# A change to a kernel

A Trainium2 kernel in raw Bass for eight cores. Each change is traced through the code before it is run; then its result is given, and at the end why.

## The reference

~~~python
import jax, jax.numpy as jnp
from jax import lax
import numpy as np
D_MODEL = 1024
BATCH = 8
SEQ = 2048
DEPTH = 1
DEC_BATCH = 128
DEC_SEQ = 8
PAST_LEN = 16384
PAGE_SIZE = 128
MIX_WIDTH = D_MODEL
GM_WIDTH = MIX_WIDTH // 2
ML_WIDTH = MIX_WIDTH - GM_WIDTH
GM_HEADS = 4
GM_HEAD_DIM = GM_WIDTH // GM_HEADS
ML_HEADS = 4
ML_HEAD_DIM = ML_WIDTH // ML_HEADS
CHUNK = 128
ML_CHUNK = 128
D_FF = 4 * D_MODEL
PLE_DIM = 256
EPS = 1e-6
SPLITS = (GM_WIDTH, 2 * GM_WIDTH, 2 * GM_WIDTH + ML_WIDTH, 2 * GM_WIDTH + 2 * ML_WIDTH,
          2 * GM_WIDTH + 3 * ML_WIDTH, 2 * GM_WIDTH + 4 * ML_WIDTH, 2 * GM_WIDTH + 4 * ML_WIDTH + ML_HEADS)
IN_COLS = 2 * GM_WIDTH + 4 * ML_WIDTH + 2 * ML_HEADS
kernel_name = "hymba_gmlp_mlstm_decoder_step"
def rmsnorm(x, g):
    xf = x.astype(jnp.float32)
    y = xf * lax.rsqrt(jnp.mean(xf * xf, axis=-1, keepdims=True) + EPS)
    return (y * g.astype(jnp.float32)).astype(x.dtype)
def layernorm(x, g, b):
    xf = x.astype(jnp.float32)
    mu = jnp.mean(xf, axis=-1, keepdims=True)
    var = jnp.mean(jnp.square(xf - mu), axis=-1, keepdims=True)
    y = (xf - mu) * lax.rsqrt(var + EPS)
    return (y * g.astype(jnp.float32) + b.astype(jnp.float32)).astype(x.dtype)
def _gmlp_mix(u, vn, w_s, b_s, L):
    B, T, _ = vn.shape
    n = T // L
    vh = vn.reshape(B, n, L, GM_HEADS, GM_HEAD_DIM)
    w = w_s[:, :L, :L]
    w = jnp.where(jnp.tril(jnp.ones((L, L), dtype=bool)), w, jnp.zeros_like(w))
    s = jnp.einsum('htj,bnjhd->bnthd', w, vh) + jnp.transpose(b_s[:, :L])[None, None, :, :, None]
    return u * s.reshape(B, T, GM_WIDTH)
def _mlstm_chunk(carry, inp):
    C, n, m = carry
    q, k, v, ig, lf = inp
    L = q.shape[2]
    b = jnp.cumsum(lf, axis=-1)
    g = b + m[..., None]
    D = b[..., :, None] - b[..., None, :] + ig[..., None, :]
    D = jnp.where(jnp.tril(jnp.ones((L, L), dtype=bool)), D, -jnp.inf)
    m_t = jnp.maximum(g, jnp.max(D, axis=-1))
    w_intra = jnp.exp(D - m_t[..., None])
    w_inter = jnp.exp(g - m_t)
    s = jnp.einsum('bhtd,bhsd->bhts', q, k) * w_intra
    num = jnp.einsum('bhts,bhse->bhte', s, v) + w_inter[..., None] * jnp.einsum('bhtd,bhde->bhte', q, C)
    den = jnp.sum(s, axis=-1) + w_inter * jnp.einsum('bhtd,bhd->bht', q, n)
    h = num / jnp.maximum(jnp.abs(den), jnp.exp(-m_t))[..., None]
    m_new = m_t[..., -1]
    w_end = jnp.exp(D[..., -1, :] - m_new[..., None])
    dec = jnp.exp(g[..., -1] - m_new)
    C_new = dec[..., None, None] * C + jnp.einsum('bhs,bhsd,bhse->bhde', w_end, k, v)
    n_new = dec[..., None] * n + jnp.einsum('bhs,bhsd->bhd', w_end, k)
    return (C_new, n_new, m_new), h
def _mlstm(q, k, v, ig, lf, state, L):
    B, T, _ = q.shape
    n = T // L
    def to_chunks(a):
        return a.astype(jnp.float32).reshape(B, n, L, ML_HEADS, ML_HEAD_DIM).transpose(1, 0, 3, 2, 4)
    def gate_chunks(a):
        return a.reshape(B, n, L, ML_HEADS).transpose(1, 0, 3, 2)
    xs = (to_chunks(q), to_chunks(k) * (ML_HEAD_DIM ** -0.5), to_chunks(v), gate_chunks(ig), gate_chunks(lf))
    state, h = lax.scan(_mlstm_chunk, state, xs)
    h = h.transpose(1, 0, 3, 2, 4).reshape(B, T, ML_WIDTH)
    return h, state
def _layer(h, pe, state, gm_len, ml_len, norm_mix, w_in, gm_ln_g, gm_ln_b, gm_ws, gm_bs,
           ml_b_i, ml_b_f, ml_norm, w_out, norm_ffn, w_up, w_down, norm_ple, w_ple_gate, w_ple_proj):
    B, T, _ = h.shape
    a = rmsnorm(h, norm_mix)
    z = a @ w_in
    u, vg, q, k, vm, o, zi, zf = jnp.split(z, SPLITS, axis=-1)
    u = jax.nn.gelu(u)
    vg = layernorm(jax.nn.gelu(vg), gm_ln_g, gm_ln_b)
    y_gm = _gmlp_mix(u, vg, gm_ws, gm_bs, gm_len)
    ig = (zi + ml_b_i).astype(jnp.float32)
    lf = jax.nn.log_sigmoid((zf + ml_b_f).astype(jnp.float32))
    hm, state = _mlstm(q, k, vm, ig, lf, state, ml_len)
    hm = rmsnorm(hm.reshape(B, T, ML_HEADS, ML_HEAD_DIM), ml_norm.reshape(ML_HEADS, ML_HEAD_DIM))
    y_ml = jax.nn.sigmoid(o) * hm.reshape(B, T, ML_WIDTH).astype(o.dtype)
    h = h + jnp.concatenate([y_gm, y_ml], axis=-1) @ w_out
    f = rmsnorm(h, norm_ffn) @ w_up
    h = h + jnp.square(jax.nn.relu(f)) @ w_down
    gate = jax.nn.sigmoid(rmsnorm(h, norm_ple) @ w_ple_gate)
    h = h + gate * (pe @ w_ple_proj)
    return h, state, vg
def setup_inputs(seed: int = 0) -> dict:
    key = jax.random.key(seed)
    ks = jax.random.split(key, 32)
    f32 = jnp.float32
    def nrm(k, shape, scale):
        return jax.random.normal(k, shape, f32) * scale
    def gain(k, shape):
        return 1.0 + 0.05 * jax.random.normal(k, shape, f32)
    f_bias = jnp.linspace(3.0, 6.0, ML_HEADS, dtype=f32)[None, :] + 0.1 * jax.random.normal(ks[11], (DEPTH, ML_HEADS), f32)
    return {
        "x_prompt": nrm(ks[0], (BATCH, SEQ, D_MODEL), 1.0),
        "x_sample": nrm(ks[1], (DEC_BATCH, DEC_SEQ, D_MODEL), 1.0),
        "p_prompt": nrm(ks[2], (DEPTH, BATCH, SEQ, PLE_DIM), 1.0),
        "p_sample": nrm(ks[3], (DEPTH, DEC_BATCH, DEC_SEQ, PLE_DIM), 1.0),
        "state_C": nrm(ks[4], (DEPTH, DEC_BATCH, ML_HEADS, ML_HEAD_DIM, ML_HEAD_DIM), 0.1),
        "state_n": jnp.abs(nrm(ks[5], (DEPTH, DEC_BATCH, ML_HEADS, ML_HEAD_DIM), 0.1)),
        "state_m": nrm(ks[6], (DEPTH, DEC_BATCH, ML_HEADS), 1.0),
        "norm_mix": gain(ks[7], (DEPTH, D_MODEL)),
        "w_in": nrm(ks[8], (DEPTH, D_MODEL, IN_COLS), D_MODEL ** -0.5),
        "gm_ln_g": gain(ks[9], (DEPTH, GM_WIDTH)),
        "gm_ln_b": nrm(ks[10], (DEPTH, GM_WIDTH), 0.02),
        "gm_ws": nrm(ks[12], (DEPTH, GM_HEADS, CHUNK, CHUNK), 0.5 * CHUNK ** -0.5),
        "gm_bs": gain(ks[13], (DEPTH, GM_HEADS, CHUNK)),
        "ml_b_i": nrm(ks[14], (DEPTH, ML_HEADS), 0.1),
        "ml_b_f": f_bias,
        "ml_norm": gain(ks[15], (DEPTH, ML_WIDTH)),
        "w_out": nrm(ks[16], (DEPTH, MIX_WIDTH, D_MODEL), MIX_WIDTH ** -0.5),
        "norm_ffn": gain(ks[17], (DEPTH, D_MODEL)),
        "w_up": nrm(ks[18], (DEPTH, D_MODEL, D_FF), D_MODEL ** -0.5),
        "w_down": nrm(ks[19], (DEPTH, D_FF, D_MODEL), D_FF ** -0.5),
        "norm_ple": gain(ks[20], (DEPTH, D_MODEL)),
        "w_ple_gate": nrm(ks[21], (DEPTH, D_MODEL, D_MODEL), D_MODEL ** -0.5),
        "w_ple_proj": nrm(ks[22], (DEPTH, PLE_DIM, D_MODEL), PLE_DIM ** -0.5),
        "norm_final": gain(ks[23], (D_MODEL,)),
    }
def reference(x_prompt, x_sample, p_prompt, p_sample, state_C, state_n, state_m,
              norm_mix, w_in, gm_ln_g, gm_ln_b, gm_ws, gm_bs, ml_b_i, ml_b_f, ml_norm,
              w_out, norm_ffn, w_up, w_down, norm_ple, w_ple_gate, w_ple_proj, norm_final):
    hp, hs = x_prompt, x_sample
    B = x_prompt.shape[0]
    Cp, Np, Mp, Vp, Cs, Ns, Ms, Vs = [], [], [], [], [], [], [], []
    for l in range(DEPTH):
        w = (norm_mix[l], w_in[l], gm_ln_g[l], gm_ln_b[l], gm_ws[l], gm_bs[l], ml_b_i[l], ml_b_f[l],
             ml_norm[l], w_out[l], norm_ffn[l], w_up[l], w_down[l], norm_ple[l], w_ple_gate[l], w_ple_proj[l])
        st0 = (jnp.zeros((B, ML_HEADS, ML_HEAD_DIM, ML_HEAD_DIM), jnp.float32),
               jnp.zeros((B, ML_HEADS, ML_HEAD_DIM), jnp.float32),
               jnp.zeros((B, ML_HEADS), jnp.float32))
        hp, (c, n, m), vg = _layer(hp, p_prompt[l], st0, CHUNK, ML_CHUNK, *w)
        Cp.append(c); Np.append(n); Mp.append(m); Vp.append(vg[:, -CHUNK:])
        sts = (state_C[l].astype(jnp.float32), state_n[l].astype(jnp.float32), state_m[l].astype(jnp.float32))
        hs, (c, n, m), vg = _layer(hs, p_sample[l], sts, DEC_SEQ, DEC_SEQ, *w)
        Cs.append(c); Ns.append(n); Ms.append(m); Vs.append(vg)
    y_prompt = rmsnorm(hp, norm_final)
    y_sample = rmsnorm(hs, norm_final)
    return (y_prompt, y_sample, jnp.stack(Cp), jnp.stack(Np), jnp.stack(Mp), jnp.stack(Vp),
            jnp.stack(Cs), jnp.stack(Ns), jnp.stack(Ms), jnp.stack(Vs))
~~~

## The kernel

This version passes the check below. Parts that the changes do not touch are left out, as marked.

~~~python
import numpy as np
import concourse.bass as bass
import concourse.mybir as mybir
from concourse.bass_utils import run_bass_kernel_spmd
F32 = mybir.dt.float32
BF16 = mybir.dt.bfloat16
AF = mybir.ActivationFunctionType
ALU = mybir.AluOpType
AX = mybir.AxisListType
EPOCH = 30000
NDMASEM = 12
BIG = 30000.0
EPS = 1e-6
NCORES = 8
def _dsize(dt):
    return mybir.dt.size(dt)
def _nelem(ap):
    n = 1
    for (_s, c) in list(ap.ap)[1:]:
        n *= c
    return n
# ... lines 22 to 31 left out
class Sched:
# ... lines 33 to 35 left out
    DMA_RATE = 330e3
# ... lines 37 to 101 left out
        eng = op.eng if op.kind == "op" else "dma"
# ... lines 103 to 142 left out
    def _record(self, kind, eng, a, b, kw, cost, reads, writes, table=None, nbytes=0, after=()):
        o = Op()
        o.idx = len(self.ops)
        o.kind, o.eng, o.a, o.b, o.kw, o.cost, o.table, o.nbytes = kind, eng, a, b, kw, cost, table, nbytes
# ... lines 147 to 153 left out
    def op(self, eng, fn, reads, writes, cost, table=None):
        return self._record("op", eng, fn, None, None, cost, reads, writes, table)
    def dma(self, out, in_, eng="sp", after=(), **kw):
        nb = 1
        for (_s, c) in list(in_.ap):
            nb *= c
        nb *= max(_dsize(in_.dtype), _dsize(out.dtype))
        return self._record("dma", eng, out, in_, kw, 0.95 if eng == "pool" else 0.08, [in_], [out], None, nb, after)
    def mm(self, out, pairs, start=True, stop=True):
        n = len(pairs)
        ins_ = []
        for (l, r) in pairs:
            ins_ += [l, r]
        def fn(e):
            ins = None
            for i, (l, r) in enumerate(pairs):
                ins = e.matmul(out, l, r, start=(start and i == 0), stop=(stop and i == n - 1))
            return ins
# ... lines 172 to 177 stand in the diff
        ops = self.ops
        for o in ops:
            o.succs = []
            o.npred = len(o.preds)
# ... lines 182 to 192 left out
        sp_free = 0.0
        table = None
        left = len(ops)
        while left:
# ... lines 197 to 214 left out
            cost = o.cost
            if o.table is not None and o.table != table:
                cost += self.TABLE_COST
                table = o.table
            o.start = t
            free[e] = t + cost
            if o.kind == "dma":
                slow = o.nbytes / self.DMA_RATE
                if e == "pool":
                    dma_free = max(dma_free, t + cost) + slow
                    o.fin = dma_free + 2.0
                else:
                    sp_free = max(sp_free, t + cost) + slow * 1.6
                    dma_free = max(dma_free, t + cost) + slow
                    o.fin = sp_free + 2.0
            else:
                o.fin = t + cost
            order.append(o)
            left -= 1
            for s in o.succs:
# ... lines 235 to 252 left out
    def _sem(self, key):
        s = self.sems.get(key)
        if s is None:
            cm = self.nc.semaphore("s_" + "_".join(str(k) for k in key))
# ... lines 257 to 281 left out
    def _emit_waits(self, eng, toks):
        for t in toks:
# ... lines 284 to 288 left out
            self.prog[eng].append(lambda e, sem=sem, val=val: e.wait_ge(sem, val))
    def _emit(self, o):
        eng = o.eng
        deps = [self.ops[p].tok for p, wait in o.preds.items() if wait]
        if o.kind == "op":
# ... lines 294 to 301 left out
            self.prog[eng].append(lambda e, fn=o.a, sem=sem: fn(e).then_inc(sem, 1))
# ... lines 303 to 319 left out
    def finish(self):
# ... lines 321 to 325 left out
        with nc.Block() as block:
            @block.tensor
            def _(e):
# ... lines 329 to 331 left out
            def _(e):
# ... lines 333 to 335 left out
            def _(e):
# ... lines 337 to 339 left out
            def _(e):
# ... lines 341 to 343 left out
            def _(e):
# ... lines 345 to 349 left out
DM = 1024
INC = 3080
DFF = 4096
PLE = 256
# ... lines 354 to 359 stand in the diff
CR_EH, CR_ONE, CR_FIRST, CR_KEEP, CR_N = 0, 512, 640, 768, 896
GN_MIX, GN_FFN, GN_PLE, GN_BS = 0, 8, 16, 24
TABLES.update({AF.Gelu_apprx_tanh: "g", AF.Tanh: "g", AF.Exp: "e", AF.Ln: "e"})
def build():
    nc = bass.Bass("TRN2", target_bir_lowering=False)
    def din(name, shape):
        return nc.dram_tensor(name, shape, F32, kind="ExternalInput").ap()
    def dout(name, shape):
        return nc.dram_tensor(name, shape, F32, kind="ExternalOutput").ap()
# ... lines 369 to 373 left out
    w_pg = din("w_pg", [DM, DM]); w_pp = din("w_pp", [PLE, DM])
    gains = din("gains", [128, 32]); rowv = din("rowv", [RV_N]); nfin = din("nfin", [DM]); mlg = din("mlg", [512])
    wsg = din("wsg", [8, 128, 128])
    cmat = din("cmat", [5, 128, 128]); csm = din("csm", [128, 16])
    crow = din("crow", [4, CR_N]); gatb = din("gatb", [4, 2])
    y_p = dout("y_p", [2048, DM]); y_s = dout("y_s", [128, DM])
    o_Cp = dout("o_Cp", [4, 128, 128]); o_Np = dout("o_Np", [4, 128]); o_Mp = dout("o_Mp", [1, 4])
    o_Vp = dout("o_Vp", [128, 512])
# ... lines 382 to 387 stand in the diff
    with ExitStack() as st:
        def aps(*xs_):
            return [x for x in xs_ if not isinstance(x, (int, float)) and x is not None]
        def act(out, in_, func, bias=None, scale=None, accum=None):
            kw = {}
            cost = 0.19 + _nelem(in_) * 0.00083
            if bias is not None:
                kw["bias"] = bias
                cost += 0.0 if isinstance(bias, (int, float)) else 0.09
            if scale is not None:
                kw["scale"] = scale
                cost += 0.0 if isinstance(scale, (int, float)) else 0.09
            if accum is not None:
                kw["accum_out"] = accum
                cost += 0.19
            return S.op("act", lambda e: e.activation(out=out, in_=in_, func=func, **kw),
                        aps(in_, bias, scale), aps(out, accum), cost, TABLES.get(func))
        def vcost(eng, out, ins, two=True, fast=False):
# ... lines 406 to 416 left out
        def tt(eng, out, in0, in1, op):
            c = vcost(eng, out, [in0, in1])
            if op == ALU.pow:
                c = 0.45 + 0.14 * _nelem(out)
            return S.op(eng, lambda e: e.tensor_tensor(out=out, in0=in0, in1=in1, op=op), [in0, in1], [out], c)
        def ts(eng, out, in0, s1, op0, s2=None, op1=None):
            kw = {}
            if op1 is not None:
                kw["op1"] = op1
            return S.op(eng, lambda e: e.tensor_scalar(out=out, in0=in0, scalar1=s1, scalar2=s2, op0=op0, **kw),
                        aps(in0, s1, s2), [out], vcost(eng, out, [in0], False, True) + 0.05)
# ... lines 428 to 431 left out
        def cp(eng, out, in_):
            if eng == "act":
                return act(out, in_, AF.Copy)
            return S.op(eng, lambda e: e.tensor_copy(out=out, in_=in_), [in_], [out],
                        vcost(eng, out, [in_], False, True))
# ... lines 437 to 449 left out
        PB = [st.enter_context(nc.psum_tensor(f"pb{i}", [128, 512], F32)) for i in range(8)]
        PBB = [p.bitcast(BF16) for p in PB]
        class Arena:
            def __init__(self, off, end):
                self.off, self.end = off, end
            def _take(self, nbytes):
                o = self.off
                self.off += (nbytes + 3) // 4 * 4
                assert self.off <= self.end, ("arena overflow", self.off, self.end)
                return o
            def f32(self, n, shape=None, **kw):
                o = self._take(n * 4) // 4
                v = AR[:, o:o + n]
                return v if shape is None else v.rearrange(shape, **kw)
            def bf(self, n, shape=None, **kw):
                o = self._take(n * 2) // 2
                v = ARB[:, o:o + n]
                return v if shape is None else v.rearrange(shape, **kw)
        class Banks:
# ... lines 469 to 471 left out
            def next(self):
                b = self.ids[self.i % len(self.ids)]
                self.i += 1
                return b
        Z = Arena(0, SB_BYTES)
        IDB = Z.bf(128)
        GN = Z.f32(32)
        CS = Z.f32(16)
        NEGH = Z.f32(8)
        SM2 = Z.f32(17 * 16, "p (t n) -> p t n", t=17)
        DECB = Z.f32(64, "p (h j) -> p h j", h=4)
        NCOL = Z.f32(64, "p (h j) -> p h j", h=4)
        KTOKS = Z.bf(512, "p (h d) -> p h d", h=4)
        VWS = Z.bf(4 * 130, "p (h e) -> p h e", h=4)
# ... lines 486 to 503 stand in the diff
        YML = A.bf(512)
# ... lines 505 to 515 stand in the diff
        KT = [A.bf(512, "p (h t) -> p h t", h=4) for _ in range(2)]
# ... lines 517 to 530 stand in the diff
        DG4 = A.f32(4)
        MLGH = A.f32(512)
        RV = A.f32(RV_N)
        NSM = 4
# ... lines 535 to 557 stand in the diff
        A3 = C.bf(DM)
# ... lines 559 to 568 stand in the diff
        THC = [W2.f32(512) for _ in range(3)]
        JK = W2.bf(DM)
        NOUT = W2.f32(64, "p (h j) -> p h j", h=4)
        KMK = [W2.bf(4 * 128, "p (j d) -> p j d", j=4) for _ in range(2)]
        CSF = [W2.f32(4 * 129, "p (j e) -> p j e", j=4) for _ in range(2)]
        def load_cast(dst_bf, src_dram, after=()):
            S.dma(dst_bf, src_dram, eng="pool", after=after)
        def small(d, off, n):
            return SMALL[:, d, off:off + n]
        def rstd_from_ss(tmp, ss, n, inv_d, out):
            ts("pool", tmp, ss, inv_d, ALU.mult, EPS, ALU.add)
            tt("pool", out, tmp, NEGH[:, 0:n], ALU.pow)
        def norm_T(ss, rs, tmp, hsrc, a_bf, aT_dst, goff, bank):
            memset("pool", ss, 0.0)
# ... lines 583 to 597 stand in the diff
        GROUPS = [TILES[g:g + GN_T] for g in range(0, 17, GN_T)]
        for k, grp in enumerate(GROUPS):
            for j, t in enumerate(grp):
                t["k"], t["j"], t["gs"] = k, j, gscr[t["g"] * 128:(t["g"] + 1) * 128, :]
        T_A = 20.0
        T_TILE = 31.0
        T_C = T_A + T_TILE * 17 + 65.0
        T_CT = 19.0
        events = []
        S.prio = 0.0
# ... lines 608 to 613 left out
        w_up_v = w_up.rearrange("(k p) n -> p k n", p=128)
        for gi_, (c0, n) in enumerate(((0, 512), (512, 512), (2560, 512), (1024, 512), (1536, 512), (2048, 512),
                                       (3072, 8))):
            S.prio = 1.0 + gi_
            load_cast(WIN[:, :, c0:c0 + n], w_in_v[:, :, c0:c0 + n])
        def setup2():
            first = [o for o in S.ops if o.eng == "pe"][:1]
# ... lines 621 to 627 stand in the diff
                cp("dve", MTB[ty], MTF[:, ty, :])
            S.dma(RV, rowv.partition_broadcast(128), after=first)
            S.dma(MLGH, mlg.partition_broadcast(128), after=first)
            ts("dve", MLGH, MLGH, 0.5, ALU.mult)
            S.dma(T01, cmat[CM_01:CM_01 + 2].rearrange("k p n -> p k n"), after=first)
            S.dma(CS, csm, after=first)
# ... lines 634 to 649 left out
        bP = Banks([1, 2])
# ... lines 651 to 653 left out
        bUp = Banks([6, 7])
        def hv(bx, by, h):
            b_ = PB[bx] if h % 2 == 0 else PB[by]
# ... lines 657 to 666 stand in the diff
            at = AT[d2]
            lhs = [at[:, kc, :] for kc in range(8)]
            def proj(col0, n, bank):
                ps = PB[bank][:, 0:n]
# ... lines 671 to 700 stand in the diff
            stt("dve", AA, pz[0:4, 0:128], GB[0:4, 0:1], BP, ALU.add, ALU.add)
            if ty == 0:
                scan(MX, AA, AA, MRUN[0:4, :], ALU.max, ALU.max)
                act(WI, MX, AF.Exp, bias=MRUN[0:4, :], scale=-1.0)
                tt("dve", EM, BP, MX, ALU.subtract)
                act(EM, EM, AF.Exp)
# ... lines 707 to 713 stand in the diff
                v3 = lambda r: r.rearrange("p (j t) -> p j t", t=8)
                tt("dve", v3(EM)[:, :, 0], v3(AA)[:, :, 0], SMT[0:4, :], ALU.max)
                tt("dve", v3(EM)[:, :, 1:8], v3(AA)[:, :, 1:8], v3(AA)[:, :, 1:8], ALU.max)
                scan(MX, CR[0:4, CR_KEEP:CR_KEEP + 128], EM, 0.0, ALU.add, ALU.max)
                tt("dve", v3(WI), SMT[0:4, :].unsqueeze(2).to_broadcast([4, 16, 8]), v3(MX), ALU.subtract)
                tt("dve", EM, BP, MX, ALU.subtract)
                tt("dve", v3(WE), v3(AA), v3(MX)[:, :, 7:8].to_broadcast([4, 16, 8]), ALU.subtract)
                for r in (WI, EM, WE):
# ... lines 722 to 754 stand in the diff
            bnstats(st6, VN_)
            bnaggr(mv, st6)
            rstd_from_ss(ltmp, mv[:, 1:2], 1, 1.0, lrs)
            ts("dve", VN_, VN_, mv[:, 0:1], ALU.subtract, lrs, ALU.mult)
            tt("pool", VN_, VN_, RV[:, RV_LNG:RV_LNG + 512], ALU.mult)
            tt("pool", VN_, VN_, RV[:, RV_LNB:RV_LNB + 512], ALU.add)
            cp("pool", VNB, VN_)
            if ty == 1:
                S.dma(o_Vs, VN_)
            elif t["i"] == NPT - 1:
# ... lines 765 to 778 stand in the diff
                for h in range(2):
                    S.dma(CSB3[h][:, :, 0:128], sC[:, h, :, :].rearrange("j d e -> d j e"), eng="pool")
        def stage_M1(t):
            ty = t["ty"]; g = t["g"]; d2 = g % 2; d3 = g % 2
            sm = lambda off, n: small(g % NSM, off, n)
# ... lines 784 to 813 stand in the diff
                if t["i"] == NPT - 1:
                    for h in range(4):
                        S.dma(o_Cp[h], CST[:, h, 0:128])
                    S.dma(o_Np.rearrange("h d -> d h"), CST[:, :, 128], allow_slow_non_contiguous=True)
            else:
                for h in range(4):
# ... lines 820 to 827 left out
                    S.mm(pq, [(QTD[:, j, :], CSB[:, j, :]) for j in range(16)])
                    act(QCS[:, h, :], pq, AF.Copy, scale=wint[:, h:h + 1])
                    tt("dve", num[:, h, :], num[:, h, :], QCS[:, h, :], ALU.add)
        def stage_M2(t):
            g = t["g"]; d2 = g % 2; d3 = g % 2
# ... lines 833 to 839 stand in the diff
            recip(rden, aden)
            memset("pool", ssq, 0.0)
            for h in range(4):
                act(JUNK, num[:, h, 0:128], AF.Square, accum=ssq[:, h:h + 1])
            tt("dve", r2, rden, rden, ALU.mult)
            tt("dve", r2, r2, ssq, ALU.mult)
            rstd_from_ss(rtmp, r2, 4, 1.0 / 128, rs2)
            tt("dve", scl, rden, rs2, ALU.mult)
            for h in range(4):
# ... lines 849 to 856 stand in the diff
                S.mm(ps_h, [(YT[d3][:, c, :], WOUT[:, c, n * 512:(n + 1) * 512]) for c in range(8)])
                hs = H1[g % NH1][:, n * 512:(n + 1) * 512]
                tt("dve", hs, hs, ps_h, ALU.add)
            S.dma(t["hs"], H1[g % NH1])
        def stage_B(t):
            sm = SM2[:, t["g"], :]
            norm_T(sm[:, 0:1], sm[:, 1:2], sm[:, 2:3], H1[t["g"] % NH1], A_BF2,
                   A2T[t["k"] % 2][:, :, t["j"] * 128:(t["j"] + 1) * 128], GN_FFN, 0)
        wu_i = [0]
        kept = {}
# ... lines 867 to 885 stand in the diff
                out = gs[:, 0:nt, f, :]
                rl = RL[f % 2][:, 0:n]
                act(rl, ps, AF.Relu)
                v = rl.rearrange("p (j t) -> p j t", t=128)
                tt("dve" if f % 2 == 0 else "pool", out, v, v, ALU.mult)
            for j, t in enumerate(grp):
                S.dma(t["gs"][:, c * 512:(c + 1) * 512], gs[:, j, :, :].rearrange("p f t -> p (f t)"))
# ... lines 893 to 899 stand in the diff
        for k, grp in enumerate(GROUPS):
            T_U = max(T_U, T_A + T_TILE * grp[-1]["g"] + 60.0)
            step = len(grp) * T_TILE / 8.0
            if k >= len(GROUPS) - 2:
                step = 8.0 if k == len(GROUPS) - 2 else 3.5
# ... lines 905 to 911 stand in the diff
            T_U += 8 * step
        bD = Banks([6, 7, 1, 2])
# ... lines 914 to 930 stand in the diff
            t["h2"] = H2[g % 4]
            S.dma(G[g % 3], t["gs"].rearrange("p (f t) -> p f t", f=32))
            S.dma(t["h2"], t["hs"])
        def stage_down(t, nn):
            gt = G[t["g"] % 3]
            ps = PB[bD.next()][:, :]
# ... lines 937 to 941 left out
        def stage_C(t):
            g = t["g"]; par = g % 2
            sm = SM2[:, g, :]
            h = t["h2"]
            S.dma(PBF[par], t["p"], eng="pool")
            ss, rs, tmp = sm[:, 4:5], sm[:, 5:6], sm[:, 6:7]
            memset("pool", ss, 0.0)
            act(A3, h, AF.Square, accum=ss)
# ... lines 950 to 962 stand in the diff
                ps_g = PB[bC1.next()][:, :]
                S.mm(ps_g, [(A3T[par][:, kc, :], WG[:, kc, nn * 512:(nn + 1) * 512]) for kc in range(8)])
                act(th, ps_g, AF.Tanh, scale=0.5)
                ps_p = PB[bC1.next()][:, :]
                S.mm(ps_p, [(PT[par][:, c, :], WP[:, c, nn * 512:(nn + 1) * 512]) for c in range(2)])
                stt("dve", th, th, 1.0, ps_p, ALU.add, ALU.mult)
# ... lines 969 to 976 left out
        def sample_state_chunk(idx):
# ... lines 978 to 985 left out
            for grp2 in ((0, 1), (2, 3)):
                bj = bSt.next()
                for k3, jj in enumerate(grp2):
                    S.mm(PB[bj][:, k3 * 129:(k3 + 1) * 129], [(kmk[:, jj, :], VWS[:, h, 0:129])])
                for k3, jj in enumerate(grp2):
                    stt("dve", csf[:, jj, :], csf[:, jj, :], DECB[:, h, j0 + jj:j0 + jj + 1],
                        PB[bj][:, k3 * 129:(k3 + 1) * 129], ALU.mult, ALU.add)
            S.dma(o_Cs[j0:j0 + 4, h, :, :].rearrange("j d e -> d j e"), csf[:, :, 0:128])
# ... lines 994 to 1000 stand in the diff
        for t in TILES:
            g = t["g"]
            T0 = T_C + T_CT * g
            events.append((T0 - 25.0, load_tile, (t,)))
            if g < 3:
                events.append((T_C + T_CT * 0.5 * g, stage_down, (t, 0)))
# ... lines 1007 to 1014 left out
        events.sort(key=lambda e: e[0])
        for tm, fn, args in events:
# ... lines 1017 to 1021 left out
def _consts():
# ... lines 1023 to 1031 left out
    cmat = np.stack([ident, t01_P, t01_S, mt_P, mt_S])
    csm = (seq[:, None] == np.arange(16)[None, :]).astype(np.float32)
    eh = np.repeat(np.eye(4, dtype=np.float32), 128, axis=1)
    first = np.tile((idx % 8 != 0).astype(np.float32), (4, 1))
# ... lines 1036 to 1038 left out
def kernel(x_prompt, x_sample, p_prompt, p_sample, state_C, state_n, state_m,
# ... lines 1040 to 1047 left out
    cmat, csm, crow = _consts()
# ... lines 1049 to 1055 left out
    shared = dict(w_in=f(w_in)[0], w_out=f(w_out)[0], w_up=f(w_up)[0], w_down=f(w_down)[0],
                  w_pg=f(w_ple_gate)[0], w_pp=f(w_ple_proj)[0], gains=f(gains), rowv=f(rowv),
# ... lines 1058 to 1069 left out
    R = res.results
# ... lines 1071 to 1082 left out
~~~

## The check

Each version is built for the chip and then run in the instruction-level simulator with its race detector on. The run must end, and the outputs must be finite and agree with the reference within bounds. A version can fail by a data race, a semaphore race, a deadlock, NaN or inf, wrong values, a read of memory that it has not written, or a refusal by the build. The simulator fills memory that was never written with NaN and refuses most reads of bytes that still belong to an earlier tile.

## Change 1, to the kernel above

~~~diff
--- before.py
+++ after.py
@@ -172,6 +172,27 @@
         f32 = 4.0 if _dsize(pairs[0][1].dtype) == 4 else 1.0
         cost = sum((max(_nelem(r), 128) / 2400.0 + 0.003) * f32 for (_l, r) in pairs)
         return self.op("pe", fn, ins_, [out], cost)
+    def pe(self, items):
+        ins_, outs, cost = [], [], 0.0
+        for out, x in items:
+            outs.append(out)
+            if x[0] == "t":
+                ins_ += [x[1], x[2]]
+                cost += 0.065
+            else:
+                for (l, r) in x:
+                    ins_ += [l, r]
+                    cost += (max(_nelem(r), 128) / 2400.0 + 0.003) * (4.0 if _dsize(r.dtype) == 4 else 1.0)
+        def fn(e):
+            ins = None
+            for out, x in items:
+                if x[0] == "t":
+                    ins = e.transpose(out, x[1], x[2])
+                else:
+                    for i, (l, r) in enumerate(x):
+                        ins = e.matmul(out, l, r, start=(i == 0), stop=(i == len(x) - 1))
+            return ins
+        return self.op("pe", fn, ins_, outs, cost)
     def tr(self, out, in_, ident):
         return self.op("pe", lambda e: e.transpose(out, in_, ident), [in_, ident], [out], 0.065)
     def schedule(self):
@@ -354,6 +375,7 @@
 NPT = 16
 SB_BYTES = 212800
 GN_T = 3
+S_POS = 7
 CM_IDENT, CM_01, CM_MT = 0, 1, 3
 RV_LNG, RV_LNB = 0, 512
 RV_N = 1024
@@ -382,6 +404,10 @@
     o_Cs = dout("o_Cs", [16, 4, 128, 128]); o_NsT = dout("o_NsT", [4, 128, 16]); o_Ms = dout("o_Ms", [16, 4])
     o_Vs = dout("o_Vs", [128, 512])
     hscr = nc.dram_tensor("hscr", [17 * 128, DM], F32, kind="Internal").ap()
+    wub = nc.dram_tensor("wub", [8 * 128, 4096], BF16, kind="Internal").ap()
+    wdb = nc.dram_tensor("wdb", [8 * 128, 4096], BF16, kind="Internal").ap()
+    wgb = nc.dram_tensor("wgb", [128, 8 * DM], BF16, kind="Internal").ap()
+    wpb = nc.dram_tensor("wpb", [128, 2 * DM], BF16, kind="Internal").ap()
     gscr = nc.dram_tensor("gscr", [17 * 128, 32 * 128], BF16, kind="Internal").ap()
     S = Sched(nc)
     from contextlib import ExitStack
@@ -486,18 +512,18 @@
         WIN_OFF = Z.off
         WIN = Z.bf(8 * INC, "p (k n) -> p k n", k=8)
         RING_OFF = Z.off
-        NRING = 4
+        NRING = 3
         WUR = [Z.bf(8 * 512, "p (k n) -> p k n", k=8) for _ in range(NRING)]
         A2T = [Z.bf(8 * 128 * GN_T, "p (k n) -> p k n", k=8) for _ in range(2)]
-        GS = [Z.bf(4 * 128 * GN_T) for _ in range(2)]
+        GS = [Z.bf(4 * 128 * GN_T) for _ in range(4)]
         WIN_W = Arena(WIN_OFF, RING_OFF)
-        WUW = [WIN_W.bf(8 * 512, "p (k n) -> p k n", k=8) for _ in range(4)]
+        WUW = [WIN_W.bf(8 * 512, "p (k n) -> p k n", k=8) for _ in range(8 - NRING)]
         RL = [Z.f32(128 * GN_T) for _ in range(2)]
         P_OFF = Z.off
         A = Arena(P_OFF, SB_BYTES)
         WOUT = A.bf(8 * DM, "p (k n) -> p k n", k=8)
         A_BF2 = A.bf(DM)
-        NH1 = 3
+        NH1 = 4
         H1 = [A.f32(DM) for _ in range(NH1)]
         YT = [A.bf(8 * 128, "p (k t) -> p k t", k=8) for _ in range(2)]
         yml_off = A.off
@@ -505,11 +531,11 @@
         JUNK = Arena(yml_off, A.off).f32(128)
         AT = [A.bf(8 * 128, "p (k n) -> p k n", k=8) for _ in range(2)]
         A_BF = A.bf(DM)
-        VN = [A.f32(512) for _ in range(2)]
-        U = [A.bf(512) for _ in range(2)]
+        VN = A.f32(512)
+        U = A.bf(512)
         VNB = A.bf(512)
         TH = A.f32(512)
-        QTOK = [A.bf(512) for _ in range(2)]
+        QTOK = A.bf(512)
         YGM = A.bf(512)
         RW = A.f32(7 * 128, "p (k t) -> p k t", k=7)
         QT = [A.bf(512, "p (h t) -> p h t", h=4) for _ in range(2)]
@@ -517,14 +543,13 @@
         KTOK = [A.bf(512, "p (h d) -> p h d", h=4) for _ in range(2)]
         VAUG = [A.bf(4 * 130, "p (h e) -> p h e", h=4)[:, :, 0:129] for _ in range(2)]
         SGM = [A.bf(512, "p (h e) -> p h e", h=4) for _ in range(2)]
-        NUM = [A.f32(4 * 129, "p (h e) -> p h e", h=4) for _ in range(2)]
+        NUM = A.f32(4 * 129, "p (h e) -> p h e", h=4)
         BIG1 = A.f32(512, "p (h s) -> p h s", h=4)
         STB = A.bf(512, "p (h s) -> p h s", h=4)
         QCS = A.f32(4 * 129, "p (h e) -> p h e", h=4)
         VW = A.bf(4 * 130, "p (h e) -> p h e", h=4)[:, :, 0:129]
         MTB = [A.bf(128)]
         CR = A.f32(CR_N)
-        IDF4 = A.f32(4)
         GB = A.f32(2)
         NBF = A.f32(1)
         NMX = A.f32(1)
@@ -535,23 +560,24 @@
         SMALL = A.f32(NSM * 80, "p (d n) -> p d n", d=NSM)
         WM = A.bf(8 * 128, "p (k n) -> p k n", k=8)
         MRUN = A.f32(1)
+        CSB3 = [A.bf(16 * 130, "p (j e) -> p j e", j=16)[:, :, 0:129] for _ in range(2)]
+        QTD = A.bf(16 * 128, "p (j t) -> p j t", j=16)
+        MTB.append(A.bf(128))
+        SMT = A.f32(16)
+        MN = A.f32(16)
+        DG64 = A.f32(64, "p (h j) -> p h j", h=4)
+        IDF = A.f32(128)
         CST = A.f32(4 * 129, "p (h e) -> p h e", h=4)
         CSTB = A.bf(4 * 130, "p (h e) -> p h e", h=4)[:, :, 0:129]
         R = Arena(RING_OFF, P_OFF)
         wtmp = R.f32(DM)
         wtb = R.bf(DM)
-        CSB3 = [R.bf(16 * 130, "p (j e) -> p j e", j=16)[:, :, 0:129] for _ in range(2)]
-        QTD = R.bf(16 * 128, "p (j t) -> p j t", j=16)
-        MTB.append(R.bf(128))
-        SMT = R.f32(16)
-        MN = R.f32(16)
-        DG64 = R.f32(64, "p (h j) -> p h j", h=4)
-        IDF = R.f32(128)
         T01 = R.f32(256, "p (k n) -> p k n", k=2)
         MTF = R.f32(256, "p (k n) -> p k n", k=2)
         C = Arena(P_OFF, SB_BYTES)
         WG = C.bf(8 * DM, "p (k n) -> p k n", k=8)
-        WD = [[WIN_W.bf(8 * 512, "p (f n) -> p f n", f=8) for _ in range(2)], []]
+        NWD0 = 1
+        WD = [[WIN_W.bf(8 * 512, "p (f n) -> p f n", f=8) for _ in range(NWD0)], []]
         WP = C.bf(2 * DM, "p (k n) -> p k n", k=2)
         G = [C.bf(32 * 128, "p (f n) -> p f n", f=32) for _ in range(2)]
         H2 = [C.f32(DM) for _ in range(2)]
@@ -559,10 +585,11 @@
         A3T = [C.bf(8 * 128, "p (k n) -> p k n", k=8) for _ in range(2)]
         PBF = [C.bf(PLE) for _ in range(2)]
         PT = [C.bf(2 * 128, "p (k n) -> p k n", k=2) for _ in range(2)]
-        C = Arena(max(C.off, SB_BYTES - 6 * 8192), SB_BYTES)
-        WD[0] += [C.bf(8 * 512, "p (f n) -> p f n", f=8) for _ in range(2)]
-        WD[1] += [C.bf(8 * 512, "p (f n) -> p f n", f=8) for _ in range(4)]
+        C = Arena(max(C.off, SB_BYTES - (7 - NWD0) * 8192), SB_BYTES)
+        WD[0] += [C.bf(8 * 512, "p (f n) -> p f n", f=8) for _ in range(4 - NWD0)]
+        WD[1] += [C.bf(8 * 512, "p (f n) -> p f n", f=8) for _ in range(3)]
         W2 = Arena(RING_OFF, P_OFF)
+        WD[1].append(W2.bf(8 * 512, "p (f n) -> p f n", f=8))
         G.append(W2.bf(32 * 128, "p (f n) -> p f n", f=32))
         H2 += [W2.f32(DM) for _ in range(2)]
         NF = W2.f32(DM)
@@ -583,15 +610,15 @@
             act(a_bf, hsrc, AF.Square, accum=ss)
             rstd_from_ss(tmp, ss, 1, 1.0 / DM, rs)
             act(a_bf, hsrc, AF.Copy, scale=rs)
-            for kc in range(8):
-                S.tr(PBB[bank][:, kc * 128:(kc + 1) * 128], a_bf[:, kc * 128:(kc + 1) * 128], IDB)
+            S.pe([(PBB[bank][:, kc * 128:(kc + 1) * 128], ("t", a_bf[:, kc * 128:(kc + 1) * 128], IDB))
+                  for kc in range(8)])
             tt("dve", aT_dst, PBB[bank][:, 0:1024].rearrange("p (k t) -> p k t", k=8),
                GN[:, goff:goff + 8].unsqueeze(2).to_broadcast([128, 8, 128]), ALU.mult)
         def ptile(i):
             return dict(ty=0, i=i, x=xp[i * 128:(i + 1) * 128, :], p=pp[i * 128:(i + 1) * 128, :],
                         y=y_p[i * 128:(i + 1) * 128, :])
         stile = dict(ty=1, i=0, x=xs, p=psm, y=y_s)
-        TILES = [stile] + [ptile(i) for i in range(NPT)]
+        TILES = [ptile(i) for i in range(S_POS)] + [stile] + [ptile(i) for i in range(S_POS, NPT)]
         for g, t in enumerate(TILES):
             t["g"] = g
             t["hs"] = hscr[g * 128:(g + 1) * 128, :]
@@ -621,7 +648,6 @@
             S.dma(CR[0:4, :], crow, after=first)
             S.dma(GB[0:4, :], gatb, after=first)
             S.dma(SMT[0:4, :], smt, after=first)
-            S.dma(IDF4[0:4, :], cmat[CM_IDENT, 0:4, 0:4], after=first)
             ts("dve", NBF[0:4, :], GB[0:4, 1:2], -1.0, ALU.mult)
             S.dma(MTF, cmat[CM_MT:CM_MT + 2].rearrange("k p n -> p k n"), after=first)
             for ty in range(2):
@@ -657,10 +683,11 @@
             return b_[:, (h // 2) * 129:(h // 2) * 129 + 129]
         def stage_N(t):
             g = t["g"]
-            if g > 0:
-                S.dma(H1[g % NH1], t["x"])
             d = g % NSM
             norm_T(small(d, 0, 1), small(d, 1, 1), small(d, 2, 1), H1[g % NH1], A_BF, AT[g % 2], GN_MIX, 0)
+        def load_x(t):
+            if t["g"] > 0:
+                S.dma(H1[t["g"] % NH1], t["x"])
         def stage_P(t):
             g = t["g"]; d2 = g % 2; d3 = g % 2
             sm = lambda off, n: small(g % NSM, off, n)
@@ -671,30 +698,29 @@
                 S.mm(ps, [(lhs[kc], WIN[:, kc, col0:col0 + n]) for kc in range(8)])
                 return ps
             ps_u = proj(0, 512, bP.next())
-            act(U[d2], ps_u, AF.Gelu_apprx_tanh)
+            act(U, ps_u, AF.Gelu_apprx_tanh)
             ps_v = proj(512, 512, bP.next())
-            act(VN[d2], ps_v, AF.Gelu_apprx_tanh)
+            act(VN, ps_v, AF.Gelu_apprx_tanh)
             ps_o = proj(2560, 512, bP.next())
             act(TH, ps_o, AF.Tanh, scale=0.5)
             stt("dve", SGM[d2], TH.rearrange("p (h e) -> p h e", h=4), 1.0,
                 MLGH.rearrange("p (h e) -> p h e", h=4), ALU.add, ALU.mult)
             ps_q = proj(1024, 512, bP.next())
-            cp("act", QTOK[d2], ps_q)
+            cp("act", QTOK, ps_q)
             ps_k = proj(1536, 512, bP.next())
             act(KTOK[d3], ps_k.rearrange("p (h d) -> p h d", h=4), AF.Copy, scale=float(128 ** -0.5))
             ps_vm = proj(2048, 512, bP.next())
             cp("dve", VAUG[d3][:, :, 0:128], ps_vm.rearrange("p (h d) -> p h d", h=4))
+            ps_g = proj(3072, 8, bP.next())
+            cp("dve", sm(64, 8), ps_g)
         def stage_G(t):
             ty = t["ty"]; g = t["g"]
-            at = AT[g % 2]
             gc = small(g % NSM, 4, 20)
             row = lambda k: RW[0:4, k, :]
             L1, BP, AA, MX, WI, EM, WE = [row(k) for k in range(7)]
             one = CR[0:4, CR_ONE:CR_ONE + 128]
             pz = PB[bM1.next()]
-            for k in range(2):
-                S.mm(pz[0:4, k * 128:(k + 1) * 128],
-                     [(WIN[:, kc, 3072 + 4 * k:3076 + 4 * k], at[:, kc, :]) for kc in range(8)])
+            S.pe([(pz[0:4, k * 128:(k + 1) * 128], ("t", small(g % NSM, 64 + 4 * k, 4), IDF)) for k in range(2)])
             act(L1, pz[0:4, 128:256], AF.Exp, bias=NBF[0:4, :], scale=-1.0)
             act(L1, L1, AF.Ln, bias=1.0)
             scan(BP, one if ty == 0 else CR[0:4, CR_FIRST:CR_FIRST + 128], L1, 0.0, ALU.mult, ALU.add)
@@ -707,7 +733,7 @@
                 ts("dve", NMX[0:4, :], MX[:, 127:128], -1.0, ALU.mult)
                 act(WE, AA, AF.Exp, bias=NMX[0:4, :])
                 tt("dve", MRUN[0:4, :], MX[:, 127:128], BP[:, 127:128], ALU.subtract)
-                ts("dve", DG4[0:4, :], IDF4[0:4, :], WI[:, 127:128], ALU.mult)
+                ts("dve", DG4[0:4, :], IDF[0:4, 0:4], WI[:, 127:128], ALU.mult)
                 if t["i"] == NPT - 1:
                     S.dma(o_Mp.rearrange("a h -> h a"), MRUN[0:4, :])
             else:
@@ -722,33 +748,29 @@
                     act(r, r, AF.Exp)
                 tt("dve", MN[0:4, :], v3(MX)[:, :, 7], v3(BP)[:, :, 7], ALU.subtract)
                 S.dma(o_Ms.rearrange("j h -> h j"), MN[0:4, :], allow_slow_non_contiguous=True)
-                tt("dve", DG64[0:4, :, :], IDF4[0:4, :].unsqueeze(2).to_broadcast([4, 4, 16]),
+                tt("dve", DG64[0:4, :, :], IDF[0:4, 0:4].unsqueeze(2).to_broadcast([4, 4, 16]),
                    v3(WI)[:, :, 7].unsqueeze(1).to_broadcast([4, 4, 16]), ALU.mult)
             pt = PB[bM1.next()]
-            for k, r in enumerate((AA, WI, EM, WE)):
-                S.tr(pt[:, 4 * k:4 * k + 4], r, IDF4[0:4, :])
-            ones4 = one
+            cols = [(pt[:, 4 * k:4 * k + 4], ("t", r, IDF[0:4, 0:4])) for k, r in enumerate((AA, WI, EM, WE))]
             if ty == 0:
-                S.mm(pt[:, 16:20], [(ones4, DG4[0:4, :])])
+                S.pe(cols + [(pt[:, 16:20], [(one, DG4[0:4, :])])])
                 cp("dve", gc, pt[:, 0:20])
             else:
-                S.mm(pt[:, 20:84], [(ones4, DG64[0:4, :, :].rearrange("p h j -> p (h j)"))])
+                S.pe(cols + [(pt[:, 20:84], [(one, DG64[0:4, :, :].rearrange("p h j -> p (h j)"))])])
                 cp("dve", gc[:, 0:16], pt[:, 0:16])
                 cp("dve", DECB.rearrange("p h j -> p (h j)"), pt[:, 20:84])
             pm = PB[bM1.next()][:, :].rearrange("p (h t) -> p h t", h=4)
-            for h in range(4):
-                S.mm(pm[:, h, :], [(IDB, MTB[ty]), (CR[0:4, CR_EH + h * 128:CR_EH + (h + 1) * 128], MX)])
+            S.pe([(pm[:, h, :], [(IDB, MTB[ty]), (CR[0:4, CR_EH + h * 128:CR_EH + (h + 1) * 128], MX)])
+                  for h in range(4)])
             for h in range(4):
                 act(BIG1[:, h, :], pm[:, h, :], AF.Exp, bias=gc[:, h:h + 1], scale=-1.0)
         def stage_P1(t):
             ty = t["ty"]; g = t["g"]; d2 = g % 2; d3 = g % 2
             sm = lambda off, n: small(g % NSM, off, n)
-            U_, VN_ = U[d2], VN[d2]
+            U_, VN_ = U, VN
             bt = bP1.next()
-            for h in range(4):
-                S.tr(PBB[bt][:, h * 128:(h + 1) * 128], QTOK[d2][:, h * 128:(h + 1) * 128], IDB)
-            for h in range(4):
-                S.tr(PBB[bt][:, 512 + h * 128:512 + (h + 1) * 128], KTOK[d3][:, h, :], IDB)
+            S.pe([(PBB[bt][:, h * 128:(h + 1) * 128], ("t", QTOK[:, h * 128:(h + 1) * 128], IDB)) for h in range(4)]
+                 + [(PBB[bt][:, 512 + h * 128:512 + (h + 1) * 128], ("t", KTOK[d3][:, h, :], IDB)) for h in range(4)])
             cp("act", QT[d2], PBB[bt][:, 0:512].rearrange("p (h t) -> p h t", h=4))
             cp("dve", KT[d2], PBB[bt][:, 512:1024].rearrange("p (h t) -> p h t", h=4))
             st6 = sm(24, 6); mv = sm(30, 2); lrs = sm(32, 1); ltmp = sm(33, 1)
@@ -765,14 +787,13 @@
                 S.dma(o_Vp, VN_)
             bs_ = bP1.next()
             ps_s = PB[bs_][:, :]
-            for h in range(4):
-                S.mm(ps_s[:, h * 128:(h + 1) * 128], [(WM[:, ty * 4 + h, :], VNB[:, h * 128:(h + 1) * 128])])
+            S.pe([(ps_s[:, h * 128:(h + 1) * 128], [(WM[:, ty * 4 + h, :], VNB[:, h * 128:(h + 1) * 128])])
+                  for h in range(4)])
             for h in range(4):
                 stt("dve", YGM[:, h * 128:(h + 1) * 128], ps_s[:, h * 128:(h + 1) * 128],
                     GN[:, GN_BS + ty * 4 + h:GN_BS + ty * 4 + h + 1], U_[:, h * 128:(h + 1) * 128], ALU.add, ALU.mult)
             by = bP1.next()
-            for h in range(4):
-                S.tr(PBB[by][:, h * 128:(h + 1) * 128], YGM[:, h * 128:(h + 1) * 128], IDB)
+            S.pe([(PBB[by][:, h * 128:(h + 1) * 128], ("t", YGM[:, h * 128:(h + 1) * 128], IDB)) for h in range(4)])
             cp("act", YT[d3][:, 0:4, :], PBB[by][:, 0:512].rearrange("p (k t) -> p k t", k=4))
             if ty == 1:
                 S.dma(NCOL, snT.rearrange("h d j -> d h j"))
@@ -784,30 +805,26 @@
             wint = sm(8, 4); wend = sm(16, 4); dec = sm(20, 4)
             bsc = bM1.next()
             ps_sc = PB[bsc][:, :].rearrange("p (h t) -> p h t", h=4)
-            for h in range(4):
-                S.mm(ps_sc[:, h, :], [(KT[d2][:, h, :], QT[d2][:, h, :])])
+            S.pe([(ps_sc[:, h, :], [(KT[d2][:, h, :], QT[d2][:, h, :])]) for h in range(4)])
             tt("dve", STB, ps_sc, BIG1, ALU.mult)
             bx, by = bM1.next(), bM1.next()
-            for h in range(4):
-                S.mm(hv(bx, by, h), [(STB[:, h, :], VAUG[d3][:, h, :])])
+            S.pe([(hv(bx, by, h), [(STB[:, h, :], VAUG[d3][:, h, :])]) for h in (0, 2, 1, 3)])
             vw_t = VW if ty == 0 else VWS[:, :, 0:129]
             tt("pool", vw_t, VAUG[d3], wend.unsqueeze(2).to_broadcast([128, 4, 129]), ALU.mult)
             if ty == 1:
                 cp("pool", KTOKS, KTOK[d3])
-            num = NUM[d2]
+            num = NUM
             for half, bk in enumerate((bx, by)):
                 cp("dve", num.rearrange("p (a b) e -> p a b e", b=2)[:, :, half, :],
                    PB[bk][:, 0:258].rearrange("p (h e) -> p h e", h=2))
             if ty == 0:
                 cx, cy = bM1.next(), bM1.next()
-                for h in range(4):
-                    S.mm(hv(cx, cy, h), [(QT[d2][:, h, :], CSTB[:, h, :])])
+                S.pe([(hv(cx, cy, h), [(QT[d2][:, h, :], CSTB[:, h, :])]) for h in (0, 2, 1, 3)])
                 for h in range(4):
                     act(QCS[:, h, :], hv(cx, cy, h), AF.Copy, scale=wint[:, h:h + 1])
                 tt("dve", num, num, QCS, ALU.add)
                 ux, uy = bM1.next(), bM1.next()
-                for h in range(4):
-                    S.mm(hv(ux, uy, h), [(KTOK[d3][:, h, :], VW[:, h, :])])
+                S.pe([(hv(ux, uy, h), [(KTOK[d3][:, h, :], VW[:, h, :])]) for h in (0, 2, 1, 3)])
                 for h in range(4):
                     stt("dve", CST[:, h, :], CST[:, h, :], dec[:, h:h + 1], hv(ux, uy, h), ALU.mult, ALU.add)
                 cp("pool", CSTB, CST)
@@ -833,7 +850,7 @@
             sm = lambda off, n: small(g % NSM, off, n)
             emt = sm(12, 4); aden = sm(36, 4); rden = sm(40, 4)
             ssq = sm(44, 4); r2 = sm(48, 4); rs2 = sm(52, 4); scl = sm(56, 4); rtmp = sm(60, 4)
-            num = NUM[d2]
+            num = NUM
             den = num[:, :, 128]
             stt("dve", aden, den, -1.0, den, ALU.mult, ALU.max)
             tt("dve", aden, aden, emt, ALU.max)
@@ -849,8 +866,7 @@
                 stt("dve", YML[:, h * 128:(h + 1) * 128], num[:, h, 0:128], scl[:, h:h + 1], SGM[g % 2][:, h, :],
                     ALU.mult, ALU.mult)
             b7 = bT.next()
-            for h in range(4):
-                S.tr(PBB[b7][:, h * 128:(h + 1) * 128], YML[:, h * 128:(h + 1) * 128], IDB)
+            S.pe([(PBB[b7][:, h * 128:(h + 1) * 128], ("t", YML[:, h * 128:(h + 1) * 128], IDB)) for h in range(4)])
             cp("act", YT[d3][:, 4:8, :], PBB[b7][:, 0:512].rearrange("p (k t) -> p k t", k=4))
             for n in range(2):
                 ps_h = PB[bP.next()][:, :]
@@ -867,19 +883,24 @@
         def load_wu(k, c):
             if k == len(GROUPS) - 1:
                 return
-            if k == len(GROUPS) - 2 and c >= 4:
-                buf = WUW[c - 4]
+            if k == len(GROUPS) - 2 and c >= NRING:
+                buf = WUW[c - NRING]
             else:
                 buf = WUR[wu_i[0] % NRING]
                 wu_i[0] += 1
             kept[c] = buf
-            load_cast(buf, w_up_v[:, :, c * 512:(c + 1) * 512])
+            scr = wub[c * 128:(c + 1) * 128, :]
+            if k == 0:
+                load_cast(buf, w_up_v[:, :, c * 512:(c + 1) * 512])
+                S.dma(scr, buf.rearrange("p k n -> p (k n)"))
+            else:
+                S.dma(buf.rearrange("p k n -> p (k n)"), scr)
         def stage_up(k, c):
             grp = GROUPS[k]
             nt = len(grp)
             n = nt * 128
             wu = kept[c]
-            gs = GS[c % 2].rearrange("p (j f t) -> p j f t", f=4, t=128)
+            gs = GS[c % 4].rearrange("p (j f t) -> p j f t", f=4, t=128)
             for f in range(4):
                 ps = PB[bUp.next()][:, 0:n]
                 S.mm(ps, [(wu[:, kc, f * 128:(f + 1) * 128], A2T[k % 2][:, kc, 0:n]) for kc in range(8)])
@@ -893,7 +914,7 @@
         events.append((T_A - 13.0, setup2, ()))
         for t in TILES:
             T0 = T_A + T_TILE * t["g"]
-            for st_, off in ((stage_N, -14.0), (stage_P, 0.0), (stage_G, 8.0), (stage_P1, 13.0), (stage_M1, 24.0), (stage_M2, 45.0),
+            for st_, off in ((load_x, -40.0), (stage_N, -14.0), (stage_P, 0.0), (stage_G, 8.0), (stage_P1, 13.0), (stage_M1, 24.0), (stage_M2, 45.0),
                              (stage_B, 58.0)):
                 events.append((T0 + off, st_, (t,)))
         T_U = 0.0
@@ -905,7 +926,7 @@
             for c in range(8):
                 lead = 34.0 if k < len(GROUPS) - 1 else 0.0
                 tl = T_U + c * step - lead
-                if k == len(GROUPS) - 2 and c >= 4:
+                if k == len(GROUPS) - 2 and c >= NRING:
                     tl = max(tl, T_A + T_TILE * 16 + 9.0)
                 events.append((tl, load_wu, (k, c)))
                 events.append((T_U + c * step, stage_up, (k, c)))
@@ -914,17 +935,28 @@
         bC0 = Banks([0])
         bC1 = Banks([3, 4])
         bSt = Banks([5])
+        def cast_second(i):
+            if i < 8:
+                nn, c = i // 4, i % 4
+                S.dma(wdb[i * 128:(i + 1) * 128, :].rearrange("p (f n) -> p f n", f=8),
+                      w_down[c * 1024:(c + 1) * 1024, nn * 512:(nn + 1) * 512].rearrange("(f p) n -> p f n", p=128),
+                      eng="pool")
+            elif i == 8:
+                S.dma(wgb.rearrange("p (k n) -> p k n", k=8), w_pg.rearrange("(k p) n -> p k n", p=128), eng="pool")
+            else:
+                S.dma(wpb.rearrange("p (k n) -> p k n", k=2), w_pp.rearrange("(k p) n -> p k n", p=128), eng="pool")
         def load_wd(nn, c):
-            load_cast(WD[nn][c], w_down[c * 1024:(c + 1) * 1024, nn * 512:(nn + 1) * 512]
-                      .rearrange("(f p) n -> p f n", p=128))
+            i = nn * 4 + c
+            S.dma(WD[nn][c].rearrange("p f n -> p (f n)"), wdb[i * 128:(i + 1) * 128, :])
         def load_second():
-            for c in range(2, 4):
+            for c in range(NWD0, 4):
                 load_wd(0, c)
-            for c in range(4):
+            for c in range(3):
                 load_wd(1, c)
-            load_cast(WP, w_pp.rearrange("(k p) n -> p k n", p=128))
-            load_cast(WG, w_pg.rearrange("(k p) n -> p k n", p=128))
+            S.dma(WP.rearrange("p k n -> p (k n)"), wpb)
+            S.dma(WG.rearrange("p k n -> p (k n)"), wgb)
         def load_nf():
+            load_wd(1, 3)
             S.dma(NF, nfin.partition_broadcast(128))
         def load_tile(t):
             g = t["g"]
@@ -950,13 +982,13 @@
             rstd_from_ss(tmp, ss, 1, 1.0 / DM, rs)
             act(A3, h, AF.Copy, scale=rs)
             b = bC0.next()
-            for kc in range(8):
-                S.tr(PBB[b][:, kc * 128:(kc + 1) * 128], A3[:, kc * 128:(kc + 1) * 128], IDB)
+            S.pe([(PBB[b][:, kc * 128:(kc + 1) * 128], ("t", A3[:, kc * 128:(kc + 1) * 128], IDB))
+                  for kc in range(8)])
             tt("dve", A3T[par], PBB[b][:, 0:1024].rearrange("p (k t) -> p k t", k=8),
                GN[:, GN_PLE:GN_PLE + 8].unsqueeze(2).to_broadcast([128, 8, 128]), ALU.mult)
             b = bC0.next()
-            for c in range(2):
-                S.tr(PBB[b][:, c * 128:(c + 1) * 128], PBF[par][:, c * 128:(c + 1) * 128], IDB)
+            S.pe([(PBB[b][:, c * 128:(c + 1) * 128], ("t", PBF[par][:, c * 128:(c + 1) * 128], IDB))
+                  for c in range(2)])
             cp("act", PT[par], PBB[b][:, 0:256].rearrange("p (k t) -> p k t", k=2))
             for nn in range(2):
                 th = THC[(2 * g + nn) % 3]
@@ -994,7 +1026,9 @@
             cp("dve", NOUT[:, h, j0:j0 + 4], csf[:, :, 128])
             if idx == 15:
                 S.dma(o_NsT.rearrange("h d j -> d h j"), NOUT)
-        for c in range(2):
+        for i in range(10):
+            events.append((T_A + T_TILE * (6 + i * 0.7), cast_second, (i,)))
+        for c in range(NWD0):
             events.append((T_A + T_TILE * 16 + 30.0, load_wd, (0, c)))
         events.append((T_A + T_TILE * 16 + 59.0, load_second, ()))
         events.append((T_C - 1.0, load_nf, ()))
~~~

### Trace

**Step 1. The hunks, in order.**
- `Sched.pe` is new: several transposes and matmul groups in one recorded op.
- `S_POS = 7`; DRAM scratch `wub`, `wdb`, `wgb`, `wpb` added.
- `NRING` 4 to 3; `GS` 2 to 4; `WUW` has `8 - NRING` = 5 buffers; `NH1` 3 to 4.
- `VN`, `U`, `QTOK`, `NUM` become single; `IDF4` is gone.
- `CSB3`, `QTD`, second `MTB`, `SMT`, `MN`, `DG64`, `IDF` move from `R` to `A`.
- `NWD0 = 1`; `WD[1][3]` goes to `W2`.
- `norm_T` and stages G, P1, M1, M2, C use `S.pe`; `load_x` is split off at -40.
- Gates are projected in `stage_P` to `sm(64, 8)` and transposed in `stage_G`.
- `load_wu` writes `wub` for k = 0 and reads it afterwards; `GS[c % 4]`.
- `cast_second`, `load_wd`, `load_second`, `load_nf` use bf16 scratch.

**Step 2. `pe`.** All operands go into one reads list and one writes list, and the last instruction carries the increment. Can an earlier one still be unfinished then? The Trainium skill's TensorE page states that matmuls start and complete in program order, so the last one's completion covers the group. Each accumulation group finishes before the next starts in its bank, and a later `first_mm` clears bits, not data. `hv` order (0, 2, 1, 3) fills the first bank, then the second. This is sound.

**Step 3. Space.** Slack may be small, so bytes are added.
- Z up to `WIN_OFF`: 256+128+64+32+1088+256+256+1024+1040 = 4144.
- WIN is 49280, so `RING_OFF` = 53424.
- Ring: 24576 + 12288 + 12288 + 3072 = 52224, so `P_OFF` = 105648.
- `A` may hold 212800 - 105648 = 107152. `WOUT` to `YML` is 39936; to `YGM` 54272; to `SGM` 68128; to `VW` 76368; to `CR` 80208; to `RV` 86384; to `MRUN` 89716; `CSB3` 98036; `QTD` 102132; to `IDF` 103284; `CST` 105348; `CSTB` 106388. It fits with 764 left.
- `WIN_W`: 5 × 8192 + 8192 = 49152 of 49280.
- C: 53248 ends at 158896; the tail starts at 163648 and six buffers end at 212800 exactly.
- W2: 43296 of 52224. R: 8192.

No arena overflows.

**Step 4. Gates.** `cp("dve", sm(64, 8), ps_g)` writes columns 64..71 of 80; `rtmp` ends at 63. The transpose takes [128, 4] with `IDF` [128, 128] to [4, 128], all fp32. `IDF`'s load is in left-out lines. `AA` and the others use `IDF[0:4, 0:4]`, which matches four partitions.

**Step 5. Single buffers and H1.** `U`, `VN`, `QTOK` are written at T0 and last read in P1 at T0+13, before the next T0+31. `NUM` is written at +24 and read at +45; the next write comes at +55. `load_x` for g records at T0-40, while `stage_B` of g-4 sits at T0-124+58 = T0-66. Those orders hold.

**Step 6. Event times of the up projection.** `T_U = max(T_U, T_A + T_TILE * grp[-1]["g"] + 60.0)`, with 17 tiles in groups of three (six groups, the last of two).
- k=0: 20+62+60 = 142, step 3·31/8 = 11.625, end 235.
- k=1: 235 to 328. k=2: 328 to 421. k=3: 421 to 514.
- k=4 = `len(GROUPS) - 2`: starts at 514, step 8, end 578.
- k=5: starts at 578, step 3.5, last event 602.5.

Loads sit at `tl = T_U + c * step - lead` with lead 34.

**Step 7. Ring of three, steady state.** Question: is a slot reloaded before its last reader is recorded? Load (0,3) takes slot 0 at 142+34.875-34 = 142.875; its previous reader `stage_up(0,0)` is at 142. The load is recorded 0.875 later, so the reader comes first. The same margin 3·11.625 - 34 = 0.875 holds through k = 1, 2 and 3, including the group boundaries, because the chunks are evenly spaced.

**Step 8. Ring at the change of step, k=3 to k=4.** `buf = WUR[wu_i[0] % NRING]`; k = 0..3 make 32 loads, so (3,c) has `wu_i` 24+c and (4,0..2) have 32, 33, 34.
- (4,0): slot 32%3 = 2, load at 514-34 = 480. Last user (3,5), number 29, slot 2: `stage_up` at 421+58.125 = 479.125. In order.
- (4,1): slot 33%3 = 0, load at 488. Last user (3,6), number 30, slot 0: `stage_up` at 421+69.75 = 490.75. The load comes first.
- (4,2): slot 34%3 = 1, load at 496. Last user (3,7), number 31, slot 1: `stage_up` at 502.375. The load comes first again.

Does a line delay these loads? `if k == len(GROUPS) - 2 and c >= NRING:` raises `tl` only for c ≥ 3. `events.sort(key=lambda e: e[0])` puts each load before the reader.

With four slots, (4,1) at 488 followed (3,5) at 479.125; (4,2) at 496 followed (3,6) at 490.75; the passing version's order held.

**Step 9. What the machine then does.** `stage_up(3,6)` reads `wu = kept[6]`, which is `WUR[0]`. The last recorded writer of those bytes is load (4,1), `S.dma(buf..., scr)` with chunk 1 of `wub`. Recorded dependences, whose code is partly left out, are by operand in record order, so the matmul would wait for the wrong load instead of running before it. The accesses are thus ordered, and no race or cycle follows. Tiles 9 to 11 get chunk 1's columns of `w_up` where chunk 6 belongs, and chunk 2's where chunk 7 belongs. `gscr` holds finite but wrong activations for 1024 of 4096 features, and `y_p` for three prompt tiles is wrong by the scale of the feed-forward term.

**Step 10. The rest, briefly.** k=4 c ≥ 3 uses `WUW[0..4]` from 525, after the last `WIN` read in `stage_P` at 516. `load_wd(0,0)` at 546 takes the tail of WIN. `load_second` at 575 follows `stage_B` of tile 16 at 574. `load_wd(1,3)` at 611 overwrites `WUR[0]` after the last up at 602.5. `cast_second` ends near 401, before those reads. The sample tile in position 7 leaves `MRUN` and `CST` alone.

**Step 11. Weighing.** The fault in step 8 is fixed by recorded order and appears on every schedule. Nothing found earlier stops the build or the run. The forecast is finite but wrong prompt outputs for tiles 9 to 11.

Verdict before the run: it gives wrong values (chance of passing: 5 in 100).

### Result

The version gave wrong values.

~~~text
output 0 (8, 2048, 1024): relative error 1.945e-01 (under 2e-2 is asked for); farthest at (6, 1328, 794): 2.119534969329834 for -0.33710765838623047
output 1 (128, 8, 1024): relative error 4.213e-03 (under 2e-2 is asked for); farthest at (59, 3, 872): 0.14703132212162018 for 0.18652093410491943
output 2 (1, 8, 4, 128, 128): relative error 5.829e-03 (under 2e-2 is asked for); farthest at (0, 1, 3, 78, 54): -0.972467303276062 for -0.9620156288146973
output 3 (1, 8, 4, 128): relative error 4.826e-03 (under 2e-2 is asked for); farthest at (0, 1, 3, 77): -0.47808289527893066 for -0.4728285074234009
output 4 (1, 8, 4): relative error 1.783e-03 (under 2e-2 is asked for); farthest at (0, 5, 1): 2.159526824951172 for 2.170154571533203
output 5 (1, 8, 128, 512): relative error 3.309e-03 (under 2e-2 is asked for); farthest at (0, 0, 75, 70): 1.6062802076339722 for 1.5797754526138306
output 6 (1, 128, 4, 128, 128): relative error 5.261e-03 (under 2e-2 is asked for); farthest at (0, 83, 0, 25, 11): 0.7185637950897217 for 0.7081201076507568
output 7 (1, 128, 4, 128): relative error 4.271e-03 (under 2e-2 is asked for); farthest at (0, 83, 0, 43): 0.29057902097702026 for 0.2857688069343567
output 8 (1, 128, 4): relative error 1.952e-03 (under 2e-2 is asked for); farthest at (0, 83, 0): 0.2768651247024536 for 0.2867356240749359
output 9 (1, 128, 8, 512): relative error 3.303e-03 (under 2e-2 is asked for); farthest at (0, 14, 0, 144): 0.8027560710906982 for 0.7790578603744507
~~~

## Trying a fix

Step 8 found it: with `NRING` 3, loads (4,1) at 488 and (4,2) at 496 precede `stage_up(3,6)` at 490.75 and `stage_up(3,7)` at 502.375. Output 0's 1.945e-01 peaks at row 1328, prompt tile 10, `g` 11, in group 3. Those loads need a shorter lead.

~~~diff
--- before.py
+++ after.py
@@ -925,5 +925,5 @@
                 step = 8.0 if k == len(GROUPS) - 2 else 3.5
             for c in range(8):
-                lead = 34.0 if k < len(GROUPS) - 1 else 0.0
+                lead = 34.0 if k < len(GROUPS) - 2 else 24.0
                 tl = T_U + c * step - lead
                 if k == len(GROUPS) - 2 and c >= NRING:
~~~

The three ring loads of group 4 move to 490, 498 and 506, after their slots' last readers at 479.125, 490.75 and 502.375, and before their own uses at 514, 522 and 530. The `WUW` loads fall between 525 and 546, each before its use. Group 5 still returns without loading, and no byte count changes. Output 0 could hide a second fault behind its large error, but the nine other outputs agree, so a pass is likely. Chance of passing: 94 in 100.

The patched version passed the check.

The run confirms that later group 4 loads restore the values; it ran in the simulator, and the patched version was not run on a chip. The patch cures the fault: (4,2) now follows its slot's last reader by 3.625. The ring of three stays. It gives up 10 of lead for (4,0), (4,6) and (4,7) and 5 for (4,5), none of which needed a delay. The 24.0 is still a fixed number, tied to these steps. No other printed place shows the same slip.

## Why change 1 failed

Events are sorted by time and then recorded in that order, so the reload of a slot of `WUR` must be recorded after the last `stage_up` that reads its old chunk. The rule comes from the code. Before the change a fourth slot protected these lines: each group 4 load replaced a chunk one place earlier. The wrong order is built into the program, so a chip would multiply by the same wrong chunks (not run).

The trace in hindsight. The forecast of wrong values was right, and step 8 decided it: its times and slots recount correctly. The "Tiles 9 to 11" of step 9 are values of `g`; in prompt rows they are tiles 8 to 10, rows 1024 to 1407. Step 9 rested on left-out lines for how dependences are recorded. Finite wrong values with no race reported settle that doubt, and outputs 1 to 9 within bounds and the patched version's pass bear out steps 4, 5 and the last sentence of step 10. The byte totals of step 3 recount as well. The trace named no second fault, and the patched version's pass showed none.

To carry over. When a rotating buffer loses a slot and its loads are placed by fixed lead times, compare each load's time with the last use of the same slot where the step length changes, since a steady-state margin (0.875 here) need not carry over.
